# A change to a kernel

A Trainium2 kernel in Tile. Each change is traced through the code before it is run; then its result is given, and at the end why.

## The inputs

From the reference program:

~~~python
D_MODEL = 1024
BATCH = 1
SEQ = 256
DEPTH = 1
N_MEM = 256
MAX_POS_OFFSET = 1024
BLOCK = 128
RMS_EPS = 1e-6
NEG_INF = -1e30
MLA_HEADS = 8
MLA_NOPE = 64
MLA_ROPE = 32
MLA_V = 64
MLA_QK_DIM = MLA_NOPE + MLA_ROPE
MLA_Q_RANK = 384
MLA_KV_RANK = 256
ROPE_THETA = 10000.0
MLA_WIDTH = MLA_HEADS * MLA_V
DIL_PAIRS = ((128, 1), (512, 4), (2048, 16))
DIL_GROUPS = 3
DIL_HEADS_PER_GROUP = 4
DIL_HEADS = DIL_GROUPS * DIL_HEADS_PER_GROUP
DIL_HEAD_DIM = 128
DIL_WIDTH = DIL_HEADS_PER_GROUP * DIL_HEAD_DIM
MEM_HEADS = 4
MEM_HEAD_DIM = 128
MEM_WIDTH = MEM_HEADS * MEM_HEAD_DIM
N_BRANCH = 3
D_FF = 2816
CONV_WIDTH = 3
OFF_Q = MLA_Q_RANK
OFF_KV = OFF_Q + MLA_KV_RANK
OFF_KR = OFF_KV + MLA_ROPE
OFF_DIL = OFF_KR + 3 * DIL_HEADS * DIL_HEAD_DIM
OFF_MEMQ = OFF_DIL + MEM_WIDTH
D_IN = OFF_MEMQ + N_BRANCH * D_MODEL
DEPTH_2 = 2
D_RG = D_MODEL
RG_HEADS = 8
RG_HEAD_DIM = D_RG // RG_HEADS
D_ML = D_MODEL
ML_HEADS = 4
ML_HEAD_DIM = D_ML // ML_HEADS
D_MIX = D_RG + D_ML
def setup_inputs(seed=0):
    out = dict(first_inputs(seed))
    for name, value in second_inputs(seed + 1).items():
        if name != "x":
            out[name + "_2"] = value
    return out
def setup_inputs(seed=0):
    import zlib
    import numpy as np
    out = dict(_drawn_inputs(seed))
    spreads = {}
    factors = {'mla_q_norm': 2.956,
     'g_mem': 3.526,
     'conv_b': 6.75,
     'norm_g_2': 8.0,
     'b_ada_2': 4.279,
     'rg_conv_b_2': 55.853,
     'rg_w_a_2': 5.336,
     'rg_b_a_2': 64.0,
     'rg_w_x_2': 2.813,
     'rg_b_x_2': 64.0,
     'rg_lambda_2': 2.944,
     'ml_conv_b_2': 8.0,
     'ml_w_if_2': 8.0,
     'ml_norm_g_2': 8.0,
     'final_g_2': 8.349}
    for name, (base, spread) in spreads.items():
        noise = np.random.default_rng([zlib.crc32(name.encode()), seed]).standard_normal(out[name].shape)
        drawn = base * np.exp(spread * noise) if base else spread * noise
        out[name] = __import__('jax').numpy.asarray(drawn.astype(out[name].dtype))
    for name, factor in factors.items():
        out[name] = (out[name] * factor).astype(out[name].dtype)
    return out
~~~

## The kernel

This version passes the check below. Parts that the changes do not touch are left out, as marked.

~~~python
import math
from contextlib import ExitStack
import numpy as np
import concourse.bass as bass
import concourse.tile as tile
from concourse import mybir
from concourse._compat import with_exitstack
F32 = mybir.dt.float32
F32R = mybir.dt.float32r
I32 = mybir.dt.int32
AF = mybir.ActivationFunctionType
ALU = mybir.AluOpType
AX = mybir.AxisListType
PSUM = bass.MemoryType.PSUM
P = 128
S = 256
D = 1024
KT = D // P
FF = 2816
FT = FF // P
EPS = 1e-6
NEG = -1e30
MLA_SCALE = 96 ** -0.5
HD_SCALE = 128 ** -0.5
# ... lines 25 to 27 left out
ROUND = 12582912.0
_COLS = [
# ... lines 30 to 35 left out
COL = {}
NCOL = 0
# ... lines 38 to 40 left out
C_ID, C_EI, C_EF, C_SEL, C_FREQ, C_SGN, NCST = 0, 128, 256, 384, 896, 897, 898
def _constants():
    cst = np.zeros((P, NCST), np.float32)
# ... lines 44 to 64 left out
def _pack256(w):
    k, n = w.shape
    kt, out = k // P, []
    for j in range(n // 256):
        for b in range(0, kt, 4):
            e = min(4, kt - b)
            blk = w[b * P:(b + e) * P, j * 256:(j + 1) * 256].reshape(e, P, 256).transpose(1, 0, 2).reshape(P, e * 256)
            if e < 4:
                blk = np.concatenate([blk, np.zeros((P, (4 - e) * 256), w.dtype)], axis=1)
            out.append(blk)
    return np.ascontiguousarray(np.stack(out))
# ... lines 76 to 131 left out
def block_kernel(ctx: ExitStack, tc: tile.TileContext, T: dict, out: bass.AP):
    nc = tc.nc
    pe, act, dve, pool, dma = nc.tensor, nc.scalar, nc.vector, nc.gpsimd, nc.sync
    cp = ctx.enter_context(tc.tile_pool(name="cp", bufs=1))
    rawp = ctx.enter_context(tc.tile_pool(name="rawp", bufs=5))
    hip = ctx.enter_context(tc.tile_pool(name="hip", bufs=4))
    lop = ctx.enter_context(tc.tile_pool(name="lop", bufs=4))
    sp = ctx.enter_context(tc.tile_pool(name="sp", bufs=1))
    t2 = ctx.enter_context(tc.tile_pool(name="t2", bufs=2))
    small = ctx.enter_context(tc.tile_pool(name="small", bufs=4))
    mmp = ctx.enter_context(tc.tile_pool(name="mmp", bufs=4, space=PSUM))
    smp = ctx.enter_context(tc.tile_pool(name="smp", bufs=4, space=PSUM))
    def mm_tile():
        return mmp.tile([P, 2, S], F32, name="mm", tag="mm")
    def sm_tile():
        return smp.tile([P, 512], F32, name="sm", tag="sm")
    def slot(i, dt=F32):
        return sp.tile([P, KT, S], dt, name=f"s{i}", tag=f"s{i}")
    def two():
        return t2.tile([P, 2, S], F32, name="two", tag="two", bufs=3)
    def one():
        return t2.tile([P, S], F32, name="one", tag="one", bufs=6)
    def tiny(n, tag="tiny"):
        return small.tile([P, n], F32, name=tag, tag=tag)
    def load(src):
        n = src.shape[-1]
        raw = rawp.tile([P, 1024], F32, name="raw", tag="raw")
        dma.dma_start(out=raw[:, :n], in_=src)
        hi = hip.tile([P, 1024], F32R, name="hi", tag="hi")
        act.copy(hi[:, :n], raw[:, :n])
        lo = lop.tile([P, 1024], F32R, name="lo", tag="lo")
        dve.tensor_tensor(out=lo[:, :n], in0=raw[:, :n], in1=hi[:, :n].bitcast(F32), op=ALU.subtract)
        return hi, lo
    def prod(dst, terms, first=True, last=True):
        n, i = 3 * len(terms), 0
        for b in range(0, len(terms), 4):
            for x, y in ((0, 2), (0, 3), (1, 2)):
                for t in terms[b:b + 4]:
                    pe.matmul(dst, lhsT=t[x], rhs=t[y], start=(first and i == 0), stop=(last and i == n - 1))
                    i += 1
    def proj(name, j, kt, H, L):
        nb = -(-kt // 4)
        blks = [load(T[name][j * nb + b][:, :min(4, kt - 4 * b) * 256]) for b in range(nb)]
        ps = mm_tile()
        for m in range(2):
            prod(ps[:, m], [
                (blks[k // 4][0][:, (k % 4) * 256 + m * P:][:, :P], blks[k // 4][1][:, (k % 4) * 256 + m * P:][:, :P], H(k), L(k))
                for k in range(kt)
            ])
        return ps
    def proj_long(name, j, kt, H, L):
        nb = -(-kt // 4)
        ps = [mm_tile()[:, 0], mm_tile()[:, 0]]
        for b in range(nb):
            e = min(4, kt - 4 * b)
            hi, lo = load(T[name][j * nb + b][:, :e * 256])
            for m in range(2):
                prod(ps[m], [(hi[:, k * 256 + m * P:][:, :P], lo[:, k * 256 + m * P:][:, :P], H(4 * b + k), L(4 * b + k)) for k in range(e)],
                     b == 0, b == nb - 1)
        return ps
    def proj_nat(name, j, H, L):
        blks = [load(T[name][j * 2 + b]) for b in range(2)]
        ps = mm_tile()
        for t in range(2):
            prod(ps[:, t], [
                (H(k)[:, t * P:(t + 1) * P], L(k)[:, t * P:(t + 1) * P],
                 blks[k // 4][0][:, (k % 4) * 256:][:, :256], blks[k // 4][1][:, (k % 4) * 256:][:, :256])
                for k in range(KT)
            ])
        return ps
    def kth(t):
        return lambda k: t[:, k]
    cols = cp.tile([P, NCOL], F32, name="cols")
    dma.dma_start(out=cols, in_=T["cols"])
    def col(name, i=0, n=1):
        return cols[:, COL[name] + i:COL[name] + i + n]
    memT = slot(7)
    xT = cp.tile([P, KT, S], F32, name="xT")
    dma.dma_start(out=memT[:, 0:4], in_=T["memT"][:, 0:4])
    dma.dma_start(out=memT[:, 4:8], in_=T["memT"][:, 4:8])
    ones_s = cp.tile([P, S], F32, name="ones_s")
    dve.memset(ones_s, 1.0)
    ones = ones_s[:, :P]
    eps = cp.tile([P, 1], F32, name="eps")
    dve.memset(eps, EPS)
    one_c = cp.tile([P, 1], F32, name="one_c")
    dve.memset(one_c, 1.0)
    cst = cp.tile([P, NCST], F32, name="cst")
    ident = cst[:, C_ID:C_ID + P]
    half = cp.tile([P, 56], F32, name="half")
    dve.tensor_scalar(out=half[:, 0:24], in0=col("b_gate", 0, 24), scalar1=0.5, scalar2=None, op0=ALU.mult)
    dve.tensor_scalar(out=half[:, 24:56], in0=col("rg_b_a_2", 0, 32), scalar1=0.5, scalar2=None, op0=ALU.mult)
    HT = [cp.tile([P, KT, S], F32R, name=n) for n in ("H", "L")]
    H, L = kth(HT[0]), kth(HT[1])
    HT2, LT2 = HT
    def square(src):
        sq = t2.tile([P, 2, S], F32, name="sq", tag="sq")
        act.activation(sq, src, AF.Square)
        return sq
    def sums(sqs):
        ps = sm_tile()[:, :S]
        for i, s in enumerate(sqs):
            pe.matmul(ps, lhsT=ones, rhs=s, start=(i == 0), stop=(i == len(sqs) - 1))
        return ps
    def rstd_of(ps, n):
        std = one()
        act.activation(std, ps, AF.Sqrt, scale=1.0 / n, bias=eps)
        r = t2.tile([P, S], F32, name="rstd", tag="rstd", bufs=3)
        dve.reciprocal(r, std)
        return r
    def sums_of(t):
        ps = sm_tile()[:, :S]
        for j in range(4):
            sq = square(t[:, 2 * j:2 * j + 2])
            for m in range(2):
                pe.matmul(ps, lhsT=ones, rhs=sq[:, m], start=(j + m == 0), stop=(j == 3 and m == 1))
        return ps
    def split_scaled(hi, lo, src, scale):
        act.activation(hi, src, AF.Identity, scale=scale)
        dve.scalar_tensor_tensor(out=lo, in0=src, scalar=scale, in1=hi.bitcast(F32), op0=ALU.mult, op1=ALU.subtract)
    def split(hi, lo, src, scale=None):
        if scale is None:
            act.copy(hi, src)
            dve.tensor_tensor(out=lo, in0=src, in1=hi.bitcast(F32), op=ALU.subtract)
        else:
            act.mul(hi, src, scale)
            dve.scalar_tensor_tensor(out=lo, in0=src, scalar=scale, in1=hi.bitcast(F32), op0=ALU.mult, op1=ALU.subtract)
    def norm_split(src, rs, gname):
        for k in range(KT):
            t = one()
            dve.scalar_tensor_tensor(out=t, in0=src[:, k], scalar=col(gname, k), in1=rs, op0=ALU.mult, op1=ALU.mult)
            split(HT2[:, k], LT2[:, k], t)
    def as_col(rs):
        ps = sm_tile()
        for t in range(2):
            pe.transpose(ps[:, t * P:(t + 1) * P], rs[:, t * P:(t + 1) * P], ident)
        c = tiny(2, "rcol")
        dve.tensor_copy(c, ps[:, 0:2 * P].rearrange("p (a b) -> p a b", a=2)[:, :, 0])
        return c
    c_act = cp.tile([P, D], F32, name="c_act")
    mod = cp.tile([P, 2, 24], F32, name="mod")
    def ada_blocks(l):
        for m in range(24):
            raw = rawp.tile([P, 1024], F32, name="raw", tag="raw")
            dma.dma_start(out=raw, in_=T[f"w_ada{l}"][m])
            dve.tensor_tensor_reduce(out=raw, in0=raw, in1=c_act, op0=ALU.mult, op1=ALU.add, scale=1.0,
                                     scalar=0.0, accum_out=mod[:, l, m:m + 1])
            yield
        dve.tensor_tensor(out=mod[:, l], in0=mod[:, l], in1=col("b_ada_2", 24 * l, 24), op=ALU.add)
        dve.scalar_tensor_tensor(out=mod[:, l, 8:16], in0=mod[:, l, 8:16], scalar=1.0, in1=col("norm_g_2", 8 * l, 8),
                                 op0=ALU.add, op1=ALU.mult)
        while True:
            yield
    ada = [ada_blocks(0), ada_blocks(1)]
    with tc.tile_pool(name="l1", bufs=1) as l1, tc.tile_pool(name="pS", bufs=1) as pS:
        mask = l1.tile([P, S], F32, name="mask")
        yT = l1.tile([P, 8, S], F32R, name="y", tag="y")
        mH, mL = slot(0, F32R), slot(1, F32R)
        for k in range(KT):
            split_scaled(mH[:, k], mL[:, k], memT[:, k], col("g_mem", k))
        mem_kq = slot(2)
        vv = slot(3)
        vmem = vv[:, 0:4].rearrange("p (t a) n -> p t (a n)", t=2)
        vmla = vv[:, 4:8].rearrange("p (t a) n -> p t (a n)", t=2)
        rs_mem = rstd_of(sums_of(memT), D)
        for j in range(2):
            ps = proj("w_memkv", j, KT, kth(mH), kth(mL))
            dve.tensor_tensor(out=mem_kq[:, 2 * j:2 * j + 2], in0=ps, in1=rs_mem.unsqueeze(1).to_broadcast([P, 2, S]), op=ALU.mult)
            if j == 0:
                dma.dma_start(out=xT[:, 0:4], in_=T["xT"][:, 0:4])
                dma.dma_start(out=xT[:, 4:8], in_=T["xT"][:, 4:8])
                dma.dma_start(out=cst, in_=T["cst"])
                dma.dma_start(out=mask, in_=T["mask"])
        rc_mem = as_col(rs_mem)
        for j in range(2):
            ps = proj_nat("w_memkv", 2 + j, kth(mH), kth(mL))
            for t in range(2):
                act.activation(vmem[:, t, j * S:(j + 1) * S], ps[:, t], AF.Identity, scale=rc_mem[:, t:t + 1])
        rs = rstd_of(sums_of(xT), D)
        norm_split(xT, rs, "g_pre_mix")
        scratch = slot(6)
        posi = scratch[:, 7].bitcast(I32)
        dma.dma_start(out=posi, in_=T["pos"][0:1, :].broadcast_to([P, S]))
        dma.dma_start(out=c_act, in_=T["c"][0:1, :].broadcast_to([P, D]))
        ang = scratch[:, 6]
        dve.tensor_copy(ang, posi)
        dve.tensor_scalar(out=ang, in0=ang, scalar1=cst[:, C_FREQ:C_FREQ + 1], scalar2=None, op0=ALU.mult)
        trig = []
        for quarter in (0.0, 0.25):
            kq = one()
            dve.tensor_scalar(out=kq, in0=ang, scalar1=1.0 / (2.0 * math.pi), scalar2=quarter, op0=ALU.mult, op1=ALU.add)
            dve.tensor_scalar(out=kq, in0=kq, scalar1=ROUND, scalar2=None, op0=ALU.add)
            dve.tensor_scalar(out=kq, in0=kq, scalar1=-ROUND, scalar2=None, op0=ALU.add)
            r = one()
            dve.scalar_tensor_tensor(out=r, in0=kq, scalar=-TWO_PI_1, in1=ang, op0=ALU.mult, op1=ALU.add)
            dve.scalar_tensor_tensor(out=r, in0=kq, scalar=-TWO_PI_2, in1=r, op0=ALU.mult, op1=ALU.add)
# ... lines 328 to 330 left out
            t = l1.tile([P, S], F32, name=f"trig{len(trig)}")
            act.activation(t, r, AF.Sin)
            trig.append(t)
        sin_t, cos_t = trig
        dve.tensor_scalar(out=sin_t, in0=sin_t, scalar1=cst[:, C_SGN:C_SGN + 1], scalar2=None, op0=ALU.mult)
        dve_t = rawp.tile([P, 1024], F32, name="raw", tag="raw")
        act.activation(dve_t, c_act, AF.Tanh, scale=0.5)
# ... lines 338 to 342 left out
        cH, cL = slot(4, F32R), slot(5, F32R)
        c_sq = []
        kpe = scratch[:, 5]
        for j in range(3):
            ps = proj("w_c", j, KT, H, L)
            for m in range(2):
                i = 2 * j + m
                if i < 5:
                    g = col("mla_q_norm", i) if i < 3 else col("mla_kv_norm", i - 3)
                    split_scaled(cH[:, i], cL[:, i], ps[:, m], g)
                    sq = scratch[:, i]
                    act.activation(sq, ps[:, m], AF.Square)
                    c_sq.append(sq)
                else:
                    t = one()
                    dve.tensor_tensor(out=t[64:128], in0=ps[0:64, m], in1=sin_t[0:64], op=ALU.mult)
                    dve.tensor_tensor(out=kpe[64:128], in0=ps[64:128, m], in1=cos_t[64:128], op=ALU.mult)
                    dve.tensor_tensor(out=kpe[64:128], in0=kpe[64:128], in1=t[64:128], op=ALU.add)
        rs_q = rstd_of(sums(c_sq[:3]), 384)
        rs_kv = rstd_of(sums(c_sq[3:]), 256)
        tq = l1.tile([P, S], F32, name="tq")
        dve.tensor_scalar(out=tq[0:64], in0=rs_q[0:64], scalar1=MLA_SCALE, scalar2=None, op0=ALU.mult)
        dve.scalar_tensor_tensor(out=tq[64:96], in0=cos_t[64:96], scalar=MLA_SCALE, in1=rs_q[64:96], op0=ALU.mult, op1=ALU.mult)
        dve.scalar_tensor_tensor(out=tq[96:128], in0=sin_t[96:128], scalar=MLA_SCALE, in1=rs_q[96:128], op0=ALU.mult, op1=ALU.mult)
        rc_kv = as_col(rs_kv)
        def normalise(sx, parts, m, negated=False):
            nm = m
            if not negated:
                nm = tiny(2, "nm")
                dve.tensor_scalar(out=nm, in0=m, scalar1=-1.0, scalar2=None, op0=ALU.mult)
            den = tiny(2, "den")
            for i, (src, a, b) in enumerate(parts):
                act.activation(sx[:, a:b], src, AF.Exp, bias=nm[:, i:i + 1], accum_out=den[:, i:i + 1])
            rd = tiny(2, "rd")
            dve.reciprocal(rd, den)
            for i, (_, a, b) in enumerate(parts):
                dve.tensor_scalar(out=sx[:, a:b], in0=sx[:, a:b], scalar1=rd[:, i:i + 1], scalar2=None, op0=ALU.mult)
        def transposed(sx, offs):
            pt = pS.tile([P, 1152], F32, name="pt", tag="pt")
            for b in range(0, len(offs), 4):
                ps = sm_tile()
                n = len(offs[b:b + 4])
                for i, o in enumerate(offs[b:b + 4]):
                    pe.transpose(ps[:, i * P:(i + 1) * P], sx[:, o:o + P], ident)
                if b == 4:
                    dve.tensor_copy(pt[:, b * P:(b + n) * P], ps[:, :n * P])
                else:
                    act.copy(pt[:, b * P:(b + n) * P], ps[:, :n * P])
            return pt
        def sx_tile():
            return pS.tile([P, 1152], F32, name="sx", tag="sx", bufs=2)
        for h in range(4):
            sc = sm_tile()
            for q in range(2):
                pe.matmul(sc[:, q * S:(q + 1) * S], lhsT=mem_kq[:, 4 + h, q * P:(q + 1) * P], rhs=mem_kq[:, h], start=True, stop=True)
            nm = tiny(2, "m")
            dve.tensor_reduce(out=nm, in_=sc.rearrange("p (q n) -> p q n", q=2), axis=AX.X, op=ALU.max, negate=True)
            sx = sx_tile()
            normalise(sx, [(sc[:, 0:S], 0, S), (sc[:, S:2 * S], S, 2 * S)], nm, negated=True)
            pt = transposed(sx, [0, S, P, S + P])
            yp = sm_tile()
            for t in range(2):
                pe.matmul(yp[:, :S], lhsT=vmem[:, t, h * P:(h + 1) * P], rhs=pt[:, t * S:(t + 1) * S], start=(t == 0), stop=(t == 1))
            split(yT[:, h], yT[:, 4 + h], yp[:, :S])
        qp, kp = slot(0), slot(1)
        act.copy(kp[64:128], kpe[64:128].unsqueeze(1).to_broadcast([64, 8, S]))
        for j in range(4):
            hi, lo = load(T["w_uq"][j])
            ps = mm_tile()
            for m in range(2):
                prod(ps[:, m], [(hi[:, k * 256 + m * P:][:, :P], lo[:, k * 256 + m * P:][:, :P], cH[:, k], cL[:, k]) for k in range(3)])
            dve.tensor_tensor(out=qp[:, 2 * j:2 * j + 2], in0=ps, in1=tq.unsqueeze(1).to_broadcast([P, 2, S]), op=ALU.mult)
        hi, lo = load(T["w_ukv"][0])
        for j in range(2):
# ... lines 417 to 419 left out
            for o in range(2):
                dve.tensor_tensor(out=kp[0:64, 4 * j + o:4 * j + o + 3:2], in0=ps[64 * o:64 * o + 64],
                                  in1=rs_kv[64 * o:64 * o + 64].unsqueeze(1).to_broadcast([64, 2, S]), op=ALU.mult)
        hi, lo = load(T["w_ukv"][1])
        for t in range(2):
            ps = mm_tile().rearrange("p a b -> p (a b)")
            tb = slice(t * P, (t + 1) * P)
            prod(ps, [(cH[:, 3 + k, tb], cL[:, 3 + k, tb], hi[:, k * 512:(k + 1) * 512], lo[:, k * 512:(k + 1) * 512]) for k in range(2)])
            act.activation(vmla[:, t], ps, AF.Identity, scale=rc_kv[:, t:t + 1])
        def merge_gates(i, name):
            tg = slot(7)
            for j in range(4):
                ps = proj(f"w_g_{name}", j, KT, H, L)
                for m in range(2):
                    b = 8 * i + 2 * j + m
                    act.activation(tg[:, 2 * j + m], ps[:, m], AF.Tanh, scale=0.5, bias=half[:, b:b + 1])
            return tg
        merged = slot(8)
        def merge_branch(name, tg, first):
            for j in range(4):
                ps = proj(f"w_br_{name}", j, 4, lambda k: yT[:, k], lambda k: yT[:, 4 + k])
                jj = slice(2 * j, 2 * j + 2)
                if first:
                    dve.scalar_tensor_tensor(out=merged[:, jj], in0=tg[:, jj], scalar=1.0, in1=ps, op0=ALU.add, op1=ALU.mult)
                else:
                    t = two()
                    dve.scalar_tensor_tensor(out=t, in0=tg[:, jj], scalar=1.0, in1=ps, op0=ALU.add, op1=ALU.mult)
                    dve.tensor_tensor(out=merged[:, jj], in0=merged[:, jj], in1=t, op=ALU.add)
        tg = merge_gates(2, "mem")
        merge_branch("mem", tg, True)
        for j in range(4):
            yp = sm_tile()
            for o in range(2):
# ... lines 453 to 464 left out
                vs = slice(64 * h, 64 * h + 64)
                pe.matmul(yo[:, 0:P], lhsT=vmla[:, 0, vs], rhs=pt[:, 0:P], start=True, stop=True)
                pe.matmul(yo[:, P:S], lhsT=vmla[:, 0, vs], rhs=pt[:, P:2 * P], start=True, stop=False)
                pe.matmul(yo[:, P:S], lhsT=vmla[:, 1, vs], rhs=pt[:, 2 * P:3 * P], start=False, stop=True)
            split(yT[:, j], yT[:, 4 + j], yp[:, :S])
        def dil_proj(p, slots):
            q, k, v = slot(slots[0]), slot(slots[1]), slot(slots[2])
            for g in range(3):
# ... lines 473 to 478 left out
                ps = proj_nat(f"w_dv{p}", g, H, L)
                act.copy(v[:, 2 * g:2 * g + 2], ps)
                next(ada[0])
                next(ada[0])
            return q, k, v
        def dil_attend(p, qkv):
            q, k, v = qkv
            ali = slot(3)
            dma.dma_start(out=ali[:, 0:6], in_=T["ali"][p][:, 0:6])
            for o in range(2):
                h = 2 * p + o
                sA, sB, sC = sm_tile(), sm_tile(), sm_tile()
                for g in range(3):
                    dst = sA[:, g * S:(g + 1) * S] if g < 2 else sB[:, 0:S]
                    pe.matmul(dst, lhsT=q[:, 2 * g + o, P:S], rhs=k[:, 2 * g + o], start=True, stop=True)
                    pe.matmul(sC[:, g * P:(g + 1) * P], lhsT=q[:, 2 * g + o, 0:P], rhs=k[:, 2 * g + o, 0:P], start=True, stop=True)
                bias = ali[:, 3 * o:3 * o + 3]
                sx = sx_tile()
                m = tiny(3, "m3")
                dve.tensor_tensor_reduce(out=sx[:, 0:512], in0=sA, in1=bias[:, 0:2].rearrange("p a b -> p (a b)"), op0=ALU.add,
                                         op1=ALU.max, scale=1.0, scalar=-3e38, accum_out=m[:, 2:3])
                dve.tensor_tensor_reduce(out=sx[:, 512:768], in0=sB[:, 0:S], in1=bias[:, 2], op0=ALU.add,
                                         op1=ALU.max, scale=1.0, scalar=m[:, 2:3], accum_out=m[:, 0:1])
                dve.tensor_tensor_reduce(out=sx[:, 768:1152].rearrange("p (a b) -> p a b", a=3),
                                         in0=sC[:, 0:384].rearrange("p (a b) -> p a b", a=3), in1=bias[:, :, P:S], op0=ALU.add,
                                         op1=ALU.max, scale=1.0, scalar=-3e38, accum_out=m[:, 1:2])
                normalise(sx, [(sx[:, 0:768], 0, 768), (sx[:, 768:1152], 768, 1152)], m[:, 0:2])
                pt = transposed(sx, [768, 896, 1024, 0, 128, 256, 384, 512, 640])
                yp = sm_tile()
                for g in range(3):
                    pe.matmul(yp[:, 0:P], lhsT=v[:, 2 * g, o * P:(o + 1) * P], rhs=pt[:, g * P:(g + 1) * P], start=(g == 0), stop=(g == 2))
# ... lines 510 to 514 left out
        merge_branch("mla", tg, False)
        dil_attend(0, set0)
        set1 = dil_proj(1, (0, 1, 2))
        dil_attend(1, set1)
        tg = merge_gates(1, "dil")
        merge_branch("dil", tg, False)
        gH, gL = slot(4, F32R), slot(5, F32R)
        for j in range(4):
            jj = slice(2 * j, 2 * j + 2)
            split(gH[:, jj], gL[:, jj], merged[:, jj], 0.5)
    def post_norm(name, kt, Hf, Lf, zslot, gname):
        z = slot(zslot)
        ps_s = sm_tile()[:, :S]
        for j in range(4):
            if kt <= 8:
                ps = proj(name, j, kt, Hf, Lf)
                sq = square(ps)
                ps = [ps[:, 0], ps[:, 1]]
            else:
                ps = proj_long(name, j, kt, Hf, Lf)
                sq = t2.tile([P, 2, S], F32, name="sq", tag="sq")
                for m in range(2):
                    act.activation(sq[:, m], ps[m], AF.Square)
            for m in range(2):
                dve.tensor_scalar(out=z[:, 2 * j + m], in0=ps[m], scalar1=col(gname, 2 * j + m), scalar2=None, op0=ALU.mult)
                pe.matmul(ps_s, lhsT=ones, rhs=sq[:, m], start=(j + m == 0), stop=(j == 3 and m == 1))
            if name == "w_down":
                for _ in range(6):
                    next(ada[1])
        r = rstd_of(ps_s, D)
        for j in range(4):
            jj = slice(2 * j, 2 * j + 2)
            dve.tensor_tensor(out=z[:, jj], in0=z[:, jj], in1=r.unsqueeze(1).to_broadcast([P, 2, S]), op=ALU.mult)
            dve.tensor_tensor(out=xT[:, jj], in0=xT[:, jj], in1=z[:, jj], op=ALU.add)
    post_norm("w_o", KT, kth(gH), kth(gL), 6, "g_post_mix")
    norm_split(xT, rstd_of(sums_of(xT), D), "g_pre_ffn")
    aH = [slot(i, F32R) for i in (0, 1, 2)]
    aL = [slot(i, F32R) for i in (3, 4, 5)]
    for f in range(FT):
        ps = proj("w_up", f, KT, H, L)
        z = two()
        for i in range(2):
            c = f + FT * i
            act.activation(z[:, i], ps[:, i], AF.Identity, scale=col("conv_w", 88 + c), bias=col("conv_b", c))
            dve.scalar_tensor_tensor(out=z[:, i, 1:], in0=ps[:, i, :S - 1], scalar=col("conv_w", 44 + c), in1=z[:, i, 1:], op0=ALU.mult, op1=ALU.add)
            dve.scalar_tensor_tensor(out=z[:, i, 2:], in0=ps[:, i, :S - 2], scalar=col("conv_w", c), in1=z[:, i, 2:], op0=ALU.mult, op1=ALU.add)
        t = one()
        act.activation(t, z[:, 0], AF.Tanh, scale=0.5)
        dve.scalar_tensor_tensor(out=t, in0=t, scalar=1.0, in1=z[:, 0], op0=ALU.add, op1=ALU.mult)
# ... lines 564 to 568 left out
    l2 = ctx.enter_context(tc.tile_pool(name="l2", bufs=1))
    pT = ctx.enter_context(tc.tile_pool(name="pT", bufs=2))
    wif = l2.tile([P, 2, 24, 32], F32, name="wif")
    for l in range(2):
        dma.dma_start(out=wif[:, l], in_=T[f"w_if{l}"])
    lam = col("rg_lambda_2", 0, 16)
    csp = l2.tile([P, 16], F32, name="csp")
    ncsp = l2.tile([P, 16], F32, name="ncsp")
    e, f, z2, w = (l2.tile([P, 16], F32, name=n) for n in ("sp_e", "sp_f", "sp_z", "sp_w"))
    act.activation(e, lam, AF.Abs)
    act.activation(e, e, AF.Exp, scale=-1.0)
    dve.tensor_scalar(out=f, in0=e, scalar1=2.0, scalar2=None, op0=ALU.add)
    dve.reciprocal(f, f)
    dve.tensor_tensor(out=f, in0=e, in1=f, op=ALU.mult)
    dve.tensor_tensor(out=z2, in0=f, in1=f, op=ALU.mult)
# ... lines 584 to 588 left out
    dve.tensor_scalar(out=e, in0=lam, scalar1=-1.0, scalar2=0.0, op0=ALU.mult, op1=ALU.max)
    dve.scalar_tensor_tensor(out=csp, in0=w, scalar=2.0, in1=e, op0=ALU.mult, op1=ALU.add)
    dve.tensor_scalar(out=csp, in0=csp, scalar1=4.0, scalar2=None, op0=ALU.mult)
    dve.tensor_scalar(out=ncsp, in0=csp, scalar1=-1.0, scalar2=None, op0=ALU.mult)
    def conv4(dst, ps, l, wname, bname, j):
        for m in range(2):
            c = 2 * j + m
            act.activation(dst[:, m], ps[:, m], AF.Identity, scale=col(wname, 32 * l + 24 + c), bias=col(bname, 8 * l + c))
            for s in (1, 2, 3):
                dve.scalar_tensor_tensor(out=dst[:, m, s:], in0=ps[:, m, :S - s], scalar=col(wname, 32 * l + 8 * (3 - s) + c),
                                         in1=dst[:, m, s:], op0=ALU.mult, op1=ALU.add)
    for l in range(2):
        rs = rstd_of(sums_of(xT), D)
        for k in range(KT):
            t = one()
            dve.scalar_tensor_tensor(out=t, in0=xT[:, k], scalar=mod[:, l, 8 + k:9 + k], in1=rs, op0=ALU.mult, op1=ALU.mult)
            act.activation(HT2[:, k], t, AF.Identity, bias=mod[:, l, k:k + 1])
            dve.scalar_tensor_tensor(out=LT2[:, k], in0=t, scalar=mod[:, l, k:k + 1], in1=HT2[:, k].bitcast(F32), op0=ALU.add, op1=ALU.subtract)
        xmH, xmL, xcH, xcL = (slot(i, F32R) for i in range(4))
        for j in range(4):
            jj = slice(2 * j, 2 * j + 2)
            ps = proj(f"w_mlx{l}", j, KT, H, L)
            split(xmH[:, jj], xmL[:, jj], ps)
            cv = two()
            conv4(cv, ps, l, "ml_conv_w_2", "ml_conv_b_2", j)
# ... lines 614 to 617 left out
        qT, kT, vN = slot(4), slot(5), slot(6)
        gp = sm_tile()[:, :S]
        n_g = [0]
        def gate_mm(idx, rhs):
            i = n_g[0]
            g = i % 4
            pe.matmul(gp[32 * g:32 * g + 32], lhsT=wif[:, l, idx], rhs=rhs, start=(i < 4), stop=(i >= 20))
            n_g[0] += 1
        for ti, (name, dst) in enumerate((("q", qT), ("k", kT))):
            for b in range(2):
                hi, lo = load(T[f"w_m{name}{l}"][b])
                for o in range(2):
# ... lines 630 to 634 left out
                    if ti == 0:
                        act.copy(dst[:, 2 * h:2 * h + 2], ps)
                    else:
                        dve.tensor_copy(dst[:, 2 * h:2 * h + 2], ps)
                    for m in range(2):
                        gate_mm(8 * ti + 2 * h + m, dst[:, 2 * h + m])
        for b in range(2):
            hi, lo = load(T[f"w_mv{l}"][b])
            for o in range(2):
                h = 2 * b + o
                ps = mm_tile()
                for t in range(2):
                    tb = slice(t * P, (t + 1) * P)
                    prod(ps[:, t], [(xmH[:, 2 * h + k, tb], xmL[:, 2 * h + k, tb], hi[:, (2 * o + k) * 256:][:, :256],
                                     lo[:, (2 * o + k) * 256:][:, :256]) for k in range(2)])
                act.copy(vN[:, 2 * h:2 * h + 2], ps)
                pv = sm_tile()
                for m in range(2):
                    for t in range(2):
                        pe.transpose(pv[:, m * S + t * P:m * S + (t + 1) * P], vN[:, 2 * h + t, m * P:(m + 1) * P], ident)
                vt = two()
                dve.tensor_copy(vt, pv.rearrange("p (a b) -> p a b", a=2))
                for m in range(2):
                    gate_mm(16 + 2 * h + m, vt[:, m])
        gs = one()
        dve.tensor_copy(gs, gp)
        pg = sm_tile()
        pe.matmul(pg[:, 0:S], lhsT=cst[:, C_EI:C_EI + P], rhs=gs, start=True, stop=True)
        pe.matmul(pg[:, S:2 * S], lhsT=cst[:, C_EF:C_EF + P], rhs=gs, start=True, stop=True)
        bi, bf = col("ml_b_if_2", 2 * l), col("ml_b_if_2", 2 * l + 1)
# ... lines 665 to 667 left out
        act.activation(fe, fe, AF.Exp, scale=-1.0)
        act.activation(fe, fe, AF.Ln, bias=one_c)
        dve.scalar_tensor_tensor(out=fx, in0=fx, scalar=0.0, in1=fe, op0=ALU.min, op1=ALU.subtract)
        B, R, M = (l2.tile([P, S], F32, name=n, tag=n) for n in ("B", "R", "M"))
# ... lines 672 to 677 left out
        em = l2.tile([P, S], F32, name="em", tag="em")
        act.activation(em, nd, AF.Exp, scale=-1.0)
# ... lines 680 to 682 left out
        rc = l2.tile([P, 2, 4], F32, name="rc", tag="rc")
# ... lines 684 to 692 left out
        for h in range(4):
            pm = sm_tile()
            pe.matmul(pm[:, 0:S], lhsT=cst[:, C_SEL + h * P:C_SEL + (h + 1) * P], rhs=M, start=True, stop=True)
            wt = pT.tile([P, 384], F32, name="wt", tag="wt")
            dve.tensor_scalar(out=wt.rearrange("p (a b) -> p a b", a=3)[:, 0::2], in0=pm[:, 0:S].rearrange("p (a b) -> p a b", a=2),
# ... lines 698 to 701 left out
            pool.affine_select(out=wd, in_=wd, pattern=[[0, 2], [1, P]], compare_op=ALU.is_ge, fill=0.0, base=0, channel_multiplier=-1)
            sc = sm_tile()
            for k in range(2):
                pe.matmul(sc[:, 0:384].rearrange("p (a b) -> p a b", a=3)[:, 0::2], lhsT=kT[:, 2 * h + k, 0:P], rhs=qT[:, 2 * h + k],
# ... lines 706 to 708 left out
            pt = l2.tile([P, 384], F32, name=f"pt{h}", tag=f"pt{h}")
            dve.scalar_tensor_tensor(out=pt, in0=sc[:, 0:384], scalar=1.0 / 16.0, in1=wt, op0=ALU.mult, op1=ALU.mult)
            pts.append(pt)
        to = slot(8)
# ... lines 713 to 715 left out
        hn = slot(4)
        dn = sm_tile()
        for h in range(4):
            pt = pts[h]
            d = dn[32 * h:32 * h + 32]
            pe.matmul(d[:, 0:P], lhsT=ones[:, 0:32], rhs=pt[:, 0:P], start=True, stop=True)
            pe.matmul(d[:, P:S], lhsT=ones[:, 0:32], rhs=pt[:, 2 * P:3 * P], start=True, stop=False)
            pe.matmul(d[:, P:S], lhsT=ones[:, 0:32], rhs=pt[:, P:2 * P], start=False, stop=True)
        da = l2.tile([P, S], F32, name="da", tag="da")
        act.activation(da, dn[:, 0:S], AF.Abs)
        dve.tensor_tensor(out=da, in0=da, in1=em, op=ALU.max)
        act.activation(da, da, AF.Square, scale=2.0 * math.sqrt(EPS))
        ms = sm_tile()
        for h in range(4):
            pt = pts[h]
            nu = sm_tile().rearrange("p (a b) -> p a b", a=2)
            for m in range(2):
                es = slice(m * P, (m + 1) * P)
                pe.matmul(nu[:, m, 0:P], lhsT=vN[:, 2 * h, es], rhs=pt[:, 0:P], start=True, stop=True)
                pe.matmul(nu[:, m, P:S], lhsT=vN[:, 2 * h, es], rhs=pt[:, 2 * P:3 * P], start=True, stop=False)
                pe.matmul(nu[:, m, P:S], lhsT=vN[:, 2 * h + 1, es], rhs=pt[:, P:2 * P], start=False, stop=True)
            jj = slice(2 * h, 2 * h + 2)
            dve.scalar_tensor_tensor(out=hn[:, jj], in0=to[:, jj], scalar=1.0, in1=nu, op0=ALU.add, op1=ALU.mult)
            sq = square(hn[:, jj])
            for m in range(2):
                pe.matmul(ms[32 * h:32 * h + 32, 0:S], lhsT=ones[:, 0:32], rhs=sq[:, m], start=(m == 0), stop=(m == 1))
        dve.scalar_tensor_tensor(out=da, in0=ms[:, 0:S], scalar=1.0 / 256.0, in1=da, op0=ALU.mult, op1=ALU.add)
        act.activation(da, da, AF.Sqrt)
        dve.reciprocal(da, da)
        av, bv = slot(2), slot(3)
        for b in range(2):
            hi, lo = load(T[f"w_rg{l}"][b])
            for o in range(4):
                h = 4 * b + o
                ps = mm_tile()
                for m in range(2):
                    prod(ps[:, m], [(hi[:, (2 * o + m) * P:][:, :P], lo[:, (2 * o + m) * P:][:, :P], xrH[:, h], xrL[:, h])])
                t = two()
                for m in range(2):
                    c = 24 + 16 * m + 8 * l + h
                    act.activation(t[:, m], ps[:, m], AF.Tanh, scale=0.5, bias=half[:, c:c + 1])
                cs = 8 * l + h
                act.activation(av[:, h], t[:, 0], AF.Exp, scale=ncsp[:, cs:cs + 1], bias=ncsp[:, cs:cs + 1])
                t3 = one()
                act.activation(t3, t[:, 0], AF.Tanh, scale=csp[:, cs:cs + 1], bias=csp[:, cs:cs + 1])
                a2 = one()
                act.activation(a2, av[:, h], AF.Square)
                dve.scalar_tensor_tensor(out=bv[:, h], in0=a2, scalar=1.0, in1=t3, op0=ALU.add, op1=ALU.mult)
                dve.scalar_tensor_tensor(out=xr[:, h], in0=t[:, 1], scalar=1.0, in1=xr[:, h], op0=ALU.add, op1=ALU.mult)
        hs = slot(5)
        act.activation(bv, bv, AF.Sqrt)
        for h in range(8):
            u = one()
            dve.scalar_tensor_tensor(out=u, in0=bv[:, h], scalar=0.5, in1=xr[:, h], op0=ALU.mult, op1=ALU.mult)
            dve.tensor_tensor_scan(hs[:, h], av[:, h], u, 0.0, op0=ALU.mult, op1=ALU.add)
        yrH, yrL = slot(0, F32R), slot(1, F32R)
        def silu_into(dH, dL, ps, src):
            t = two()
            act.activation(t, ps, AF.Tanh, scale=0.5)
            dve.scalar_tensor_tensor(out=t, in0=t, scalar=1.0, in1=ps, op0=ALU.add, op1=ALU.mult)
            dve.tensor_tensor(out=t, in0=t, in1=src, op=ALU.mult)
            split(dH, dL, t, 0.5)
# ... lines 778 to 782 left out
        for j in range(4):
            jj = slice(2 * j, 2 * j + 2)
            pb = sm_tile()
            pe.matmul(pb[:, 0:S], lhsT=cst[:, C_SEL + j * P:C_SEL + (j + 1) * P], rhs=da, start=True, stop=True)
            for m in range(2):
                dve.scalar_tensor_tensor(out=hn[:, 2 * j + m], in0=hn[:, 2 * j + m], scalar=col("ml_norm_g_2", 8 * l + 2 * j + m),
                                         in1=pb[:, 0:S], op0=ALU.mult, op1=ALU.mult)
            ps = proj(f"w_mlz{l}", j, KT, H, L)
            silu_into(ymH[:, jj], ymL[:, jj], ps, hn[:, jj])
        for name, yh, yl in ((f"w_outr{l}", yrH, yrL), (f"w_outm{l}", ymH, ymL)):
            for j in range(4):
                ps = proj(name, j, KT, kth(yh), kth(yl))
                for m in range(2):
                    k = 2 * j + m
                    dve.scalar_tensor_tensor(out=xT[:, k], in0=ps[:, m], scalar=mod[:, l, 16 + k:17 + k], in1=xT[:, k], op0=ALU.mult, op1=ALU.add)
    rs = rstd_of(sums_of(xT), D)
    for j in range(4):
        for m in range(2):
            k = 2 * j + m
            dve.scalar_tensor_tensor(out=xT[:, k], in0=xT[:, k], scalar=col("final_g_2", k), in1=rs, op0=ALU.mult, op1=ALU.mult)
        dma.dma_start(out=out[:, 2 * j:2 * j + 2], in_=xT[:, 2 * j:2 * j + 2])
def kernel(**inputs):
    import concourse.bacc as _bacc
    from concourse.bass_utils import run_bass_kernel_spmd as _run
    nc = _bacc.Bacc("TRN2", target_bir_lowering=False, num_devices=1)
    arrays = _layout(inputs)
    T = {n: nc.dram_tensor(f"in_{n}", list(a.shape), mybir.dt.from_np(a.dtype), kind="ExternalInput").ap() for n, a in arrays.items()}
    out = nc.dram_tensor("out_0", [P, KT, S], F32, kind="ExternalOutput").ap()
    with tile.TileContext(nc) as tc:
        block_kernel(tc, T, out)
    r = _run(nc, [{f"in_{n}": a for n, a in arrays.items()}], core_ids=[0])
    got = r.results[0]["out_0"]
    return np.ascontiguousarray(got.transpose(1, 0, 2).reshape(D, S).T).reshape(1, S, D)
~~~

## The check

Each version is built for the chip and then run in the instruction-level simulator with its race detector on. The run must end, and the outputs must be finite and agree with the reference within bounds. A version can fail by a data race, a semaphore race, a deadlock, NaN or inf, wrong values, a read of memory that it has not written, or a refusal by the build. The simulator fills memory that was never written with NaN and refuses most reads of bytes that still belong to an earlier tile. Tile gives a tile its slot at its first write; tiles of one tag take their slots in the order in which the code first writes them, while other ready work may be reordered; a deadlock over slots is found when the kernel is built. The race detector takes semaphore waits and drains, with what follows from them, as order. Queue order serves between TensorE's matmuls and transposes, except in the row-tile case below; on another engine it does not order a compute instruction's write after an earlier compute instruction's read, whatever the distance. It also counts as data races, when nothing orders them, two engines on one PSUM bank and 32-partition quadrant, reads included; two matmuls from different row tiles of one tiling mode into one bank and quadrant; and two Pool instructions in which different Q7 cores both read or both write the same 16 partitions, the cores being counted from each operand's start partition. A wait on an engine's compute instruction covers its earlier compute instructions. Most reads of SBUF or PSUM bytes last written under another tensor's name are refused, padding included.

## Change 1, to the kernel above

~~~diff
--- before.py
+++ after.py
@@ -228,23 +228,37 @@
         sq = t2.tile([P, 2, S], F32, name="sq", tag="sq")
         act.activation(sq, src, AF.Square)
         return sq
-    def sums(sqs):
+    def sum_banks():
+        return [sm_tile()[:, :P], sm_tile()[:, :P]]
+    def add_sums(ps, sqs, first, last):
+        n = len(sqs)
+        for t in range(2):
+            for i, s in enumerate(sqs):
+                pe.matmul(ps[t], lhsT=s[:, t * P:(t + 1) * P], rhs=ones, start=(first and i == 0), stop=(last and i == n - 1))
+    def rstd_of(ps, n):
+        v, r, w = tiny(2, "v"), tiny(2, "r"), tiny(2, "w")
+        for t in range(2):
+            dve.tensor_scalar(out=v[:, t:t + 1], in0=ps[t][:, 0:1], scalar1=1.0 / n, scalar2=EPS, op0=ALU.mult, op1=ALU.add)
+        act.activation(r, v, AF.Sqrt)
+        dve.reciprocal(r, r)
+        dve.tensor_tensor(out=w, in0=r, in1=r, op=ALU.mult)
+        dve.scalar_tensor_tensor(out=w, in0=w, scalar=-0.5, in1=v, op0=ALU.mult, op1=ALU.mult)
+        dve.scalar_tensor_tensor(out=r, in0=w, scalar=1.5, in1=r, op0=ALU.add, op1=ALU.mult)
+        return r
+    def spread(r):
         ps = sm_tile()[:, :S]
-        for i, s in enumerate(sqs):
-            pe.matmul(ps, lhsT=ones, rhs=s, start=(i == 0), stop=(i == len(sqs) - 1))
+        for t in range(2):
+            pe.matmul(ps[:, t * P:(t + 1) * P], lhsT=r[:, t:t + 1].to_broadcast([P, P]), rhs=ident, start=True, stop=True)
         return ps
-    def rstd_of(ps, n):
-        std = one()
-        act.activation(std, ps, AF.Sqrt, scale=1.0 / n, bias=eps)
+    def kept(ps):
         r = t2.tile([P, S], F32, name="rstd", tag="rstd", bufs=3)
-        dve.reciprocal(r, std)
+        act.copy(r, ps)
         return r
     def sums_of(t):
-        ps = sm_tile()[:, :S]
+        ps = sum_banks()
         for j in range(4):
             sq = square(t[:, 2 * j:2 * j + 2])
-            for m in range(2):
-                pe.matmul(ps, lhsT=ones, rhs=sq[:, m], start=(j + m == 0), stop=(j == 3 and m == 1))
+            add_sums(ps, [sq[:, 0], sq[:, 1]], j == 0, j == 3)
         return ps
     def split_scaled(hi, lo, src, scale):
         act.activation(hi, src, AF.Identity, scale=scale)
@@ -261,13 +275,6 @@
             t = one()
             dve.scalar_tensor_tensor(out=t, in0=src[:, k], scalar=col(gname, k), in1=rs, op0=ALU.mult, op1=ALU.mult)
             split(HT2[:, k], LT2[:, k], t)
-    def as_col(rs):
-        ps = sm_tile()
-        for t in range(2):
-            pe.transpose(ps[:, t * P:(t + 1) * P], rs[:, t * P:(t + 1) * P], ident)
-        c = tiny(2, "rcol")
-        dve.tensor_copy(c, ps[:, 0:2 * P].rearrange("p (a b) -> p a b", a=2)[:, :, 0])
-        return c
     c_act = cp.tile([P, D], F32, name="c_act")
     mod = cp.tile([P, 2, 24], F32, name="mod")
     def ada_blocks(l):
@@ -293,7 +300,8 @@
         vv = slot(3)
         vmem = vv[:, 0:4].rearrange("p (t a) n -> p t (a n)", t=2)
         vmla = vv[:, 4:8].rearrange("p (t a) n -> p t (a n)", t=2)
-        rs_mem = rstd_of(sums_of(memT), D)
+        rc_mem = rstd_of(sums_of(memT), D)
+        rs_mem = kept(spread(rc_mem))
         for j in range(2):
             ps = proj("w_memkv", j, KT, kth(mH), kth(mL))
             dve.tensor_tensor(out=mem_kq[:, 2 * j:2 * j + 2], in0=ps, in1=rs_mem.unsqueeze(1).to_broadcast([P, 2, S]), op=ALU.mult)
@@ -302,12 +310,11 @@
                 dma.dma_start(out=xT[:, 4:8], in_=T["xT"][:, 4:8])
                 dma.dma_start(out=cst, in_=T["cst"])
                 dma.dma_start(out=mask, in_=T["mask"])
-        rc_mem = as_col(rs_mem)
         for j in range(2):
             ps = proj_nat("w_memkv", 2 + j, kth(mH), kth(mL))
             for t in range(2):
                 act.activation(vmem[:, t, j * S:(j + 1) * S], ps[:, t], AF.Identity, scale=rc_mem[:, t:t + 1])
-        rs = rstd_of(sums_of(xT), D)
+        rs = spread(rstd_of(sums_of(xT), D))
         norm_split(xT, rs, "g_pre_mix")
         scratch = slot(6)
         posi = scratch[:, 7].bitcast(I32)
@@ -358,13 +365,16 @@
                     dve.tensor_tensor(out=t[64:128], in0=ps[0:64, m], in1=sin_t[0:64], op=ALU.mult)
                     dve.tensor_tensor(out=kpe[64:128], in0=ps[64:128, m], in1=cos_t[64:128], op=ALU.mult)
                     dve.tensor_tensor(out=kpe[64:128], in0=kpe[64:128], in1=t[64:128], op=ALU.add)
-        rs_q = rstd_of(sums(c_sq[:3]), 384)
-        rs_kv = rstd_of(sums(c_sq[3:]), 256)
+        ps_q, ps_kv = sum_banks(), sum_banks()
+        add_sums(ps_q, c_sq[:3], True, True)
+        rs_q = spread(rstd_of(ps_q, 384))
+        add_sums(ps_kv, c_sq[3:], True, True)
+        rc_kv = rstd_of(ps_kv, 256)
+        rs_kv = kept(spread(rc_kv))
         tq = l1.tile([P, S], F32, name="tq")
         dve.tensor_scalar(out=tq[0:64], in0=rs_q[0:64], scalar1=MLA_SCALE, scalar2=None, op0=ALU.mult)
         dve.scalar_tensor_tensor(out=tq[64:96], in0=cos_t[64:96], scalar=MLA_SCALE, in1=rs_q[64:96], op0=ALU.mult, op1=ALU.mult)
         dve.scalar_tensor_tensor(out=tq[96:128], in0=sin_t[96:128], scalar=MLA_SCALE, in1=rs_q[96:128], op0=ALU.mult, op1=ALU.mult)
-        rc_kv = as_col(rs_kv)
         def normalise(sx, parts, m, negated=False):
             nm = m
             if not negated:
@@ -524,7 +534,7 @@
             split(gH[:, jj], gL[:, jj], merged[:, jj], 0.5)
     def post_norm(name, kt, Hf, Lf, zslot, gname):
         z = slot(zslot)
-        ps_s = sm_tile()[:, :S]
+        ps_s = sum_banks()
         for j in range(4):
             if kt <= 8:
                 ps = proj(name, j, kt, Hf, Lf)
@@ -537,17 +547,17 @@
                     act.activation(sq[:, m], ps[m], AF.Square)
             for m in range(2):
                 dve.tensor_scalar(out=z[:, 2 * j + m], in0=ps[m], scalar1=col(gname, 2 * j + m), scalar2=None, op0=ALU.mult)
-                pe.matmul(ps_s, lhsT=ones, rhs=sq[:, m], start=(j + m == 0), stop=(j == 3 and m == 1))
+            add_sums(ps_s, [sq[:, 0], sq[:, 1]], j == 0, j == 3)
             if name == "w_down":
                 for _ in range(6):
                     next(ada[1])
-        r = rstd_of(ps_s, D)
+        r = spread(rstd_of(ps_s, D))
         for j in range(4):
             jj = slice(2 * j, 2 * j + 2)
             dve.tensor_tensor(out=z[:, jj], in0=z[:, jj], in1=r.unsqueeze(1).to_broadcast([P, 2, S]), op=ALU.mult)
             dve.tensor_tensor(out=xT[:, jj], in0=xT[:, jj], in1=z[:, jj], op=ALU.add)
     post_norm("w_o", KT, kth(gH), kth(gL), 6, "g_post_mix")
-    norm_split(xT, rstd_of(sums_of(xT), D), "g_pre_ffn")
+    norm_split(xT, spread(rstd_of(sums_of(xT), D)), "g_pre_ffn")
     aH = [slot(i, F32R) for i in (0, 1, 2)]
     aL = [slot(i, F32R) for i in (3, 4, 5)]
     for f in range(FT):
@@ -598,7 +608,7 @@
                 dve.scalar_tensor_tensor(out=dst[:, m, s:], in0=ps[:, m, :S - s], scalar=col(wname, 32 * l + 8 * (3 - s) + c),
                                          in1=dst[:, m, s:], op0=ALU.mult, op1=ALU.add)
     for l in range(2):
-        rs = rstd_of(sums_of(xT), D)
+        rs = spread(rstd_of(sums_of(xT), D))
         for k in range(KT):
             t = one()
             dve.scalar_tensor_tensor(out=t, in0=xT[:, k], scalar=mod[:, l, 8 + k:9 + k], in1=rs, op0=ALU.mult, op1=ALU.mult)
@@ -740,8 +750,12 @@
             for m in range(2):
                 pe.matmul(ms[32 * h:32 * h + 32, 0:S], lhsT=ones[:, 0:32], rhs=sq[:, m], start=(m == 0), stop=(m == 1))
         dve.scalar_tensor_tensor(out=da, in0=ms[:, 0:S], scalar=1.0 / 256.0, in1=da, op0=ALU.mult, op1=ALU.add)
-        act.activation(da, da, AF.Sqrt)
-        dve.reciprocal(da, da)
+        r0, w0 = one(), one()
+        act.activation(r0, da, AF.Sqrt)
+        dve.reciprocal(r0, r0)
+        dve.tensor_tensor(out=w0, in0=r0, in1=r0, op=ALU.mult)
+        dve.scalar_tensor_tensor(out=w0, in0=w0, scalar=-0.5, in1=da, op0=ALU.mult, op1=ALU.mult)
+        dve.scalar_tensor_tensor(out=da, in0=w0, scalar=1.5, in1=r0, op0=ALU.add, op1=ALU.mult)
         av, bv = slot(2), slot(3)
         for b in range(2):
             hi, lo = load(T[f"w_rg{l}"][b])
@@ -795,7 +809,7 @@
                 for m in range(2):
                     k = 2 * j + m
                     dve.scalar_tensor_tensor(out=xT[:, k], in0=ps[:, m], scalar=mod[:, l, 16 + k:17 + k], in1=xT[:, k], op0=ALU.mult, op1=ALU.add)
-    rs = rstd_of(sums_of(xT), D)
+    rs = spread(rstd_of(sums_of(xT), D))
     for j in range(4):
         for m in range(2):
             k = 2 * j + m
~~~

### Trace

1. Hunks in order.
 - `sums` becomes `sum_banks` (two tag `sm` tiles, `[:, :P]` each) and `add_sums` (square as `lhsT`, `ones` as `rhs`).
 - `rstd_of` now writes `v`, `r`, `w`, each `[P, 2]`, in pool `small`, bufs=4.
 - `spread` is new: one `sm` tile, matmuls with `r[:, t:t + 1]` broadcast and `ident`. `kept` copies it to tag `rstd`.
 - `sums_of` uses two banks.
 - `as_col` is removed.
 - `rc_mem` and `rs_mem` are computed before the `w_memkv` loop.
 - The xT norm keeps `rs` in PSUM.
 - The q and kv norms use four sum tiles and two spread tiles.
 - `post_norm` holds two `sm` tiles over its loop.
 - `g_pre_ffn`, the layer loop and the final norm use `spread`.
 - The `da` root gets a refinement step with two `one()` tiles.

2. Mathematics of `add_sums`. `lhsT=s[:, t * P:(t + 1) * P]` is K=128 features by M=128 tokens and `rhs=ones` is `[P, P]`, so `ps[t][tok, n]` is the sum of squares of token t*128+tok in every column. `rstd_of` reads column 0. For D: v = sum/1024 + EPS, r = 1/sqrt(v), w = r*r, w = -0.5*w*v, r = (w + 1.5)*r. That is one Newton step for 1/sqrt(v), and it is finite because v is at least 1e-6. The values are right.

3. Accumulation flags. Do the two groups clear each other? In `sums_of` at j=0, `ps[0]` gets start at i=0 and then `ps[1]` gets start at i=0. Each is a separate `sm_tile()`, 512 fp32, a whole bank. The Trainium skill's PSUM page says `first_mm` clears only the bank holding the output. At j=1 and j=2 neither flag is set, and at j=3 stop comes at i=1. The groups stay intact.

4. Mathematics of `spread`. out[m, n] = sum over p of r[p, t] * ident[p, n] = r[n, t], provided `ident` is the identity. Column t*128+n then holds that token's factor on all partitions. The two matmuls share a bank, each with start=True. The second clears bits, not data, and nothing accumulates later, so the first half stays. The stationary operand steps 0 along the free dimension, with dim 0 stepping one row, so its partition form is legal.

5. Who writes `ident`? `ident = cst[:, C_ID:C_ID + P]` is a view of `cst`, which is only allocated by `cst = cp.tile([P, NCST], F32, name="cst")`. The lines after it write `half`, from `cols`, and not `cst`. The only printed write is `dma.dma_start(out=cst, in_=T["cst"])`, inside `for j in range(2)` under `if j == 0`.

6. Order of the first call. The new lines are:
 - `rc_mem = rstd_of(sums_of(memT), D)`
 - `rs_mem = kept(spread(rc_mem))`
 - `for j in range(2):`, with `ps = proj("w_memkv", ...)`, the multiply, and then the `cst` DMA at j=0.

 Thus `spread(rc_mem)` issues `pe.matmul(..., rhs=ident, ...)` twice in program order before the trip j=0 issues the DMA. Before the change, the first user of `ident` was `as_col(rs_mem)`, which stood after this loop.

7. Could Tile place the DMA first by reordering? Dependencies are taken from access history in program order. When the matmul is recorded, `cst` has no writer, so no read-after-write edge exists. The later DMA instead becomes a write after that read and must wait for the matmul. The read can only see bytes of `cst` that nothing wrote.

8. Does an earlier tile's data or a hidden write rescue it? Pool `cp` has bufs=1 and each tile there has its own name, entered at the start, so no earlier tile supplies identity values. The omitted lines before this point are 25-131, which hold constants and layout. The lines between the `cst` allocation and the loop are all printed. Nothing fills the bytes. The simulator holds NaN there, and K=128 products with NaN would put NaN into `rs_mem` as well. The read itself comes first.

9. PSUM slots around q and kv. First writes come in the order ps_q0, ps_q1, spread_q, ps_kv0, ps_kv1, spread_kv, because the calls to `sm_tile()` take no slot. With four slots, ps_kv1 waits for ps_q0, whose last reader is the `v` scaling, and that precedes spread_q. spread_kv takes ps_q1. `rs_q` lives on in its slot until `tq`. No cycle appears.

10. `post_norm`. Two `sm` tiles stay open, `proj` uses tag `mm`, and `spread` takes a third. `sq` has two buffers and is read by the matmuls of its own trip. This closes on four `sm` slots.

11. Operand placement. `norm_split` has src in SBUF and `rs` in PSUM. `tq` reads `cos_t` in SBUF with `rs_q` in PSUM. The `post_norm` multiply reads z in SBUF with r in PSUM. The projections in PSUM use the `kept` copies in SBUF (`rs_mem`, `rs_kv`). Each VectorE instruction thus has at most one PSUM tensor input, as the Trainium skill's PSUM page requires.

12. Small tags. `r` has four buffers. `rc_mem` is the first, then xT, q and `rc_kv`. The fifth, in `post_norm`, needs a free slot; that of `rc_mem`, whose last read is the `vmem` scaling, is free long before. `da`: `r0` and `w0` are two of six `one` tiles, and `da` is overwritten only after w0 has read it. Both close.

13. Weighing. The one fault found is step 6: `spread(rc_mem)` reads `cst` before its only write, on every schedule. It is met almost at the start, ahead of any value comparison. NaN would follow from the same read, but the read of unwritten memory is the primary event. The forecast is a failure by a read of memory never written, with NaN the nearest alternative.

Verdict before the run: it reads memory that it has not written, or goes out of bounds (chance of passing: 3 in 100).

### Result

The version read memory that it had not written, or went out of bounds.

~~~text
RuntimeError: Attempt to read data for sbuf tensor cst_94 (id: 12) accessed memory that's uninitialized
~~~

## Trying a fix

Step 6 found it: the message's `cst_94` (id: 12) is the tile `cst`, read through `ident` in `spread(rc_mem)` before its DMA. The load has to precede that call in program order, so it moves to the allocation, ahead of every user.

~~~diff
--- before.py
+++ after.py
@@ -218,4 +218,5 @@
     dve.memset(one_c, 1.0)
     cst = cp.tile([P, NCST], F32, name="cst")
+    dma.dma_start(out=cst, in_=T["cst"])
     ident = cst[:, C_ID:C_ID + P]
     half = cp.tile([P, 56], F32, name="half")
@@ -309,5 +310,4 @@
                 dma.dma_start(out=xT[:, 0:4], in_=T["xT"][:, 0:4])
                 dma.dma_start(out=xT[:, 4:8], in_=T["xT"][:, 4:8])
-                dma.dma_start(out=cst, in_=T["cst"])
                 dma.dma_start(out=mask, in_=T["mask"])
         for j in range(2):
~~~

The DMA now writes all 898 columns of `cst` before any matmul reads `ident`, so Tile records a read after a write and makes the matmul wait. No tile or byte is added. The remaining risk is a fault the early stop hid, such as one in the values; steps 9, 10 and 12 find the slots and buffers closing. A pass is likely. Chance of passing: 91 in 100.

The patched version passed the check.

The run confirms that loading `cst` at its allocation is enough, and that no hidden fault in the flags or values followed; the patched version was not run on a chip. It cures the fault and keeps the whole change. It gives up issuing this load behind the first `w_memkv` blocks and the `xT` loads. A place just before `rc_mem = rstd_of(sums_of(memT), D)` would also precede the read.

## Why change 1 failed

The deciding rule is that a read needs its write earlier in program order, for Tile waits only on writers already traced. It comes from the code and the refusal. Before the change, `sums_of` and `rstd_of` did not read `ident`, so nothing used the identity ahead of its load. A chip would be harmed (not run): `rs_mem` would be computed from whatever SBUF held there.

The trace in hindsight. Steps 5 to 7 decided it: they name the view, the sole DMA and the program order. Step 8 has one false phrase: "The omitted lines before this point are 25-131". The omitted ranges there are 25 to 27, 30 to 35, 38 to 40, 44 to 64 and 76 to 131; `_pack256` and the `C_ID` line are printed between them. Its conclusion stands, since the lines from the allocation of `cst` to the loop are all printed. The patched version keeps the same sum banks, `spread` and refinement, so the closures on slots, flags and operands in steps 2 to 4 and 9 to 12 agree with its pass. The NaN alternative in step 13 was not reached.

To carry over. When a change moves a computation earlier or gives a helper a new constant operand, find the write that fills that constant and check that it stands before the first new reader in program order, above all if that write sits inside a later loop.
